# A change to a kernel

A Trainium2 kernel in Tile. Each change is traced through the code before it is run; then its result is given, and at the end why.

## The inputs

From the reference program:

~~~python
D_MODEL = 1024
BATCH = 1
SEQ = 1024
DEPTH = 1
GRID_W = 64
CTX_LEN = 256
N_FOURIER_GROUPS = 4
FOURIER_GROUP_W = 128
FOURIER_W = N_FOURIER_GROUPS * FOURIER_GROUP_W
N_HEADS = 8
QK_NOPE = 64
QK_ROPE = 32
HEAD_QK = QK_NOPE + QK_ROPE
V_DIM = 64
Q_LORA = 256
KV_LORA = 128
MLA_W = N_HEADS * V_DIM
N_BRANCH = 2
D_FF = 4 * D_MODEL
D_IN = FOURIER_W + Q_LORA + KV_LORA + QK_ROPE + N_BRANCH * D_MODEL
ROPE_THETA = 10000.0
Q_BLOCK = 128
EPS = 1e-6
kernel_name = "hybrid_fourier_mla_dit_block"
_drawn_inputs = setup_inputs
def setup_inputs(seed: int = 0) -> dict:
    key = jax.random.key(seed)
    ks = jax.random.split(key, 24)
    D, L = D_MODEL, DEPTH
    def w(k, shape, fan_in, mult=1.0):
        return jax.random.normal(k, shape, jnp.float32) * (mult * fan_in ** -0.5)
    def gain(k, shape):
        return 1.0 + 0.05 * jax.random.normal(k, shape, jnp.float32)
    return {
        "x": jax.random.normal(ks[0], (BATCH, SEQ, D), jnp.float32),
        "c": jax.random.normal(ks[1], (BATCH, D), jnp.float32),
        "ctx": jax.random.normal(ks[2], (BATCH, CTX_LEN, D), jnp.float32),
        "c_ctx": jax.random.normal(ks[3], (D,), jnp.float32),
        "ada_w": w(ks[4], (L, D, 6 * D), D, 0.5),
        "ada_b": 0.02 * jax.random.normal(ks[5], (L, 6 * D), jnp.float32),
        "norm1_g": gain(ks[6], (L, D)),
        "norm2_g": gain(ks[7], (L, D)),
        "w_in": w(ks[8], (L, D, D_IN), D),
        "b_gate": 0.02 * jax.random.normal(ks[9], (L, N_BRANCH * D), jnp.float32),
        "w_fourier": w(ks[10], (L, FOURIER_W, D), FOURIER_W),
        "q_norm_g": gain(ks[11], (L, Q_LORA)),
        "w_qb": w(ks[12], (L, Q_LORA, N_HEADS * HEAD_QK), Q_LORA),
        "kv_norm_g": gain(ks[13], (L, KV_LORA)),
        "w_kvb": w(ks[14], (L, KV_LORA, N_HEADS * (QK_NOPE + V_DIM)), KV_LORA),
        "q_gain": gain(ks[15], (L, HEAD_QK)),
        "k_gain": gain(ks[16], (L, HEAD_QK)),
        "w_mla_o": w(ks[17], (L, MLA_W, D), MLA_W),
        "w_out": w(ks[18], (L, D, D), D),
        "w_up": w(ks[19], (L, D, D_FF), D),
        "w_down": w(ks[20], (L, D_FF, D), D_FF),
    }
def setup_inputs(seed=0):
    import zlib
    import numpy as np
    out = dict(_drawn_inputs(seed))
    spreads = {}
    factors = {'ctx': 8.0,
     'c_ctx': 6.662,
     'norm1_g': 7.972,
     'b_gate': 23.109,
     'q_norm_g': 8.0,
     'w_qb': 3.945,
     'kv_norm_g': 8.0,
     'q_gain': 8.0,
     'k_gain': 8.0,
     'norm2_g': 4.965}
    for name, (base, spread) in spreads.items():
        noise = np.random.default_rng([zlib.crc32(name.encode()), seed]).standard_normal(out[name].shape)
        drawn = base * np.exp(spread * noise) if base else spread * noise
        out[name] = __import__('jax').numpy.asarray(drawn.astype(out[name].dtype))
    for name, factor in factors.items():
        out[name] = (out[name] * factor).astype(out[name].dtype)
    return out
~~~

## The kernel

This version passes the check below.

~~~python
import math
from contextlib import ExitStack, nullcontext
import concourse.bass as bass
import concourse.tile as tile
from concourse import mybir
from concourse._compat import with_exitstack
from concourse.masks import make_identity
F32 = mybir.dt.float32
F32R = mybir.dt.float32r
F16 = mybir.dt.float16
BF16 = mybir.dt.bfloat16
I32 = mybir.dt.int32
AF = mybir.ActivationFunctionType
ALU = mybir.AluOpType
AX = mybir.AxisListType
P = 128
T = 1024
HF = 512
NC_ = 256
KB = 8
NH = 8
EPS = 1e-6
ADAB, N1G, N2G, BG, QNG, KVNG, QG, KG, KN = 0, 48, 56, 64, 80, 82, 83, 84, 85
LN_PS = 14.0 * math.log(2.0)
@with_exitstack
def hybrid_layer_kernel(ctx, tc, xT, ctxT, cvec, cctx, adaw, smalls, w_in4, w_in, w_qb, w_kvk, w_kvv, w_fo, w_f64,
                        w_mo, w_out, w_up, w_dn, tab, cch, sch, cpos, spos, alt, out):
    nc = tc.nc
    cst = ctx.enter_context(tc.tile_pool(name="cst", bufs=1))
    heap = ctx.enter_context(tc.tile_pool(name="heap", bufs=1))
    ps = ctx.enter_context(tc.tile_pool(name="ps", bufs=1, space=bass.MemoryType.PSUM))
    dp = ctx.enter_context(tc.tile_pool(name="dp", bufs=1, space=bass.MemoryType.DRAM))
    cnt = [0]
    def nm(s):
        cnt[0] += 1
        return f"{s}{cnt[0]}"
    def U(shape=(P, HF), dt=F32):
        return heap.tile(list(shape), dt, name=nm("u"), tag="u", bufs=58)
    def Tm(shape=(P, HF), dt=F32):
        return heap.tile(list(shape), dt, name=nm("t"), tag="t", bufs=8)
    def AB(shape, dt=F32):
        return heap.tile(list(shape), dt, name=nm("ab"), tag="ab", bufs=5)
    PB = {"p0": 2, "p1": 2, "p2": 2, "p4": 2}
    CYC = ["p0", "p1", "p2", "p4"]
    cyc = [0]
    def PS(tag=None, shape=(P, HF)):
        if tag is None:
            tag = CYC[cyc[0] % 4]
            cyc[0] += 1
        return ps.tile(list(shape), F32, name=nm("ps"), tag=tag, bufs=PB[tag])
    def D(shape, dt=F32):
        return dp.tile(list(shape), dt, name=nm("d"))
    def f32(ap):
        return ap.bitcast(F32)
    def mm(o, l, r, start, stop):
        return nc.tensor.matmul(o, lhsT=l, rhs=r, start=start, stop=stop)
    def mm3(o, trip, start=True, stop=True):
        n = len(trip)
        m0 = None
        for i, (lh, ll, rh, rl) in enumerate(trip):
            m = mm(o, lh, rh, start and i == 0, False)
            m0 = m0 or m
            mm(o, lh, rl, False, False)
            mm(o, ll, rh, False, stop and i == n - 1)
        return m0.ins
    def tt(o, a, b, op, eng=None):
        (eng or nc.vector).tensor_tensor(out=o, in0=a, in1=b, op=op)
    def stt(o, a, s, b, op0, op1):
        nc.vector.scalar_tensor_tensor(out=o, in0=a, scalar=s, in1=b, op0=op0, op1=op1)
    def act(o, i, f, **k):
        nc.scalar.activation(out=o, in_=i, func=f, **k)
    def split(src, h, l, eng=None):
        act(h, src, AF.Copy)
        tt(l, src, f32(h), ALU.subtract, eng)
    def wsplit(src, rows=P, cols=T, eng=None):
        raw = heap.tile([rows, cols], F32, name=nm("wr"), tag="wr", bufs=2)
        nc.sync.dma_start(out=raw, in_=src)
        h = heap.tile([rows, cols], F32R, name=nm("wh"), tag="wh", bufs=3)
        l = heap.tile([rows, cols], F32R, name=nm("wl"), tag="wl", bufs=3)
        split(raw, h, l, eng)
        return h, l
    def rchain(pin, inv, rows, n, mk):
        v = mk((rows, n))
        nc.vector.tensor_scalar(out=v, in0=pin, scalar1=inv, scalar2=EPS, op0=ALU.mult, op1=ALU.add)
        y = mk((rows, n))
        act(y, v, AF.Abs_reciprocal_sqrt)
        s = mk((rows, n))
        act(s, y, AF.Square)
        stt(v, v, -0.5, s, ALU.mult, ALU.mult)
        stt(s, v, 1.5, y, ALU.add, ALU.mult)
        return s
    sm = cst.tile([P, 86], F32, name="sm")
    nc.sync.dma_start(out=sm, in_=smalls)
    ones = cst.tile([P, P], F32, name="ones")
    nc.vector.memset(ones, 1.0)
    onesr = cst.tile([P, P], F32R, name="onesr")
    act(onesr, ones, AF.Copy)
    ident = cst.tile([P, P], F32, name="ident")
    make_identity(nc, ident)
    adam = cst.tile([P, 48], F32, name="adam")
    adac = cst.tile([P, 16], F32, name="adac")
    ax = cst.tile([P, 8], F32, name="ax")
    ac = cst.tile([P, 8], F32, name="ac")
    ax2 = cst.tile([P, 8], F32, name="ax2")
    g1h = cst.tile([P, 8], F32, name="g1h")
    bg2 = cst.tile([P, 16], F32, name="bg2")
    nc.vector.tensor_scalar_mul(out=bg2, in0=sm[:, BG:BG + 16], scalar1=0.5)
    qgs = cst.tile([P, 1], F32, name="qgs")
    nc.vector.tensor_scalar_mul(out=qgs, in0=sm[:, QG:QG + 1], scalar1=96.0 ** -0.5)
    lnps = cst.tile([P, 1], F32, name="lnps")
    nc.vector.memset(lnps, LN_PS)
    selq = cst.tile([P, 15], F32, name="selq")
    nc.vector.memset(selq, 0.0)
    nc.vector.memset(selq[:, 7:8], 1.0)
    selk = cst.tile([P, 14], F32, name="selk")
    nc.vector.memset(selk, 0.0)
    nc.vector.memset(selk[0:64, 6:7], 1.0)
    nc.vector.memset(selk[64:128, 7:8], 1.0)
    def ada(sil, blk, col, mk="wr"):
        bias = sm[:, ADAB + blk:ADAB + blk + 1]
        if mk == "u":
            for i in range(2):
                raw = U()
                nc.sync.dma_start(out=raw, in_=adaw[blk][:, i * HF:(i + 1) * HF])
                junk = Tm((P, HF), BF16)
                nc.vector.tensor_tensor_reduce(out=junk, in0=raw, in1=sil[i], scale=1.0,
                                               scalar=col if i else bias, op0=ALU.mult, op1=ALU.add, accum_out=col)
            return
        raw = AB((P, T)) if mk == "ab" else heap.tile([P, T], F32, name=nm("wr"), tag="wr", bufs=2)
        nc.sync.dma_start(out=raw, in_=adaw[blk])
        junk = Tm((P, T), BF16)
        nc.vector.tensor_tensor_reduce(out=junk, in0=raw, in1=sil, scale=1.0, scalar=bias,
                                       op0=ALU.mult, op1=ALU.add, accum_out=col)
    def stats_mm(o, sqs):
        for i, s in enumerate(sqs):
            mm(o, ones, s, i == 0, i == len(sqs) - 1)
    def modul(xk, a, R, b, h, l, n=HF, pool=False):
        t = Tm((P, n))
        stt(t, xk, a, R, ALU.mult, ALU.mult)
        if pool:
            act(t, t, AF.Identity, bias=b)
            split(t, h, l, nc.gpsimd)
            return
        act(h, t, AF.Identity, bias=b)
        stt(l, t, b, f32(h), ALU.add, ALU.subtract)
    gate_d = [[D([P, HF]) for _ in range(2)] for _ in range(16)]
    wq_d = [[D([96, HF]) for _ in range(2)] for _ in range(NH)]
    CN = [HF, HF, NC_]
    wk_d = [[D([P, CN[c]]) for c in range(3)] for _ in range(4)]
    kro_d = [D([32, CN[c]]) for c in range(3)]
    rq_d = [D([8, HF]) for _ in range(2)]
    rk_d = [D([8, CN[c]]) for c in range(3)]
    p_d = [D([P, 514]) for _ in range(2)] + [D([4, 514])]
    q_d = [D([P, HF]) for _ in range(2)]
    sil = heap.tile([P, T], F32, name="sil", tag="sil", bufs=1)
    nc.sync.dma_start(out=sil, in_=cvec.broadcast_to([P, T]))
    act(sil, sil, AF.Silu)
    silc = U(), U()
    hxh = [[None, None] for _ in range(KB)]
    hxl = [[None, None] for _ in range(KB)]
    def x_load(half, k):
        x = U()
        nc.sync.dma_start(out=x, in_=xT[k][:, half * HF:(half + 1) * HF])
        return x
    def x_sq(pst, x, j):
        sq = [Tm(), Tm()]
        for i in range(2):
            act(sq[i], x[i], AF.Square)
        tt(sq[0], sq[0], sq[1], ALU.add)
        mm(pst, ones, sq[0], j == 0, j == KB // 2 - 1)
    def hx_make(k, half, pool):
        h, l = U(dt=F32R), U(dt=F32R)
        modul(xs[half][k], ax[:, k:k + 1], R01[half], adam[:, k:k + 1], h, l, pool=pool)
        hxh[k][half], hxl[k][half] = h, l
    def ada1(k):
        ada(sil, 8 + k, adam[:, 8 + k:9 + k], "ab")
        stt(ax[:, k:k + 1], adam[:, 8 + k:9 + k], 1.0, sm[:, N1G + k:N1G + k + 1], ALU.add, ALU.mult)
        ada(sil, k, adam[:, k:k + 1], "ab")
    wk8 = []
    wpair = [None]
    def wk_load(k):
        raw = Tm()
        nc.sync.dma_start(out=raw, in_=w_in4[k])
        if k < 6:
            if k % 2 == 0:
                wpair[0] = (heap.tile([P, 2, HF], F32R, name=nm("wh"), tag="wh", bufs=3),
                            heap.tile([P, 2, HF], F32R, name=nm("wl"), tag="wl", bufs=3))
            h, l = wpair[0][0][:, k % 2], wpair[0][1][:, k % 2]
        else:
            h, l = U(dt=F32R), U(dt=F32R)
        split(raw, h, l, nc.gpsimd)
        wk8.append((h, l))
    xs, R01 = [[], []], []
    for half in range(2):
        pst = PS("p2")
        for j in range(KB // 2):
            xs[half] += [x_load(half, 2 * j), x_load(half, 2 * j + 1)]
            x_sq(pst, xs[half][2 * j:2 * j + 2], j)
            if j == 1 and half == 0:
                for i in range(2):
                    nc.sync.dma_start(out=silc[i], in_=cctx[:, i * HF:(i + 1) * HF].broadcast_to([P, HF]))
                    act(silc[i], silc[i], AF.Silu)
            if j == 3:
                ada1(half)
                wk_load(half)
        R01.append(rchain(pst, 1.0 / T, P, HF, U))
    acc4 = [[PS(t) for t in ("p0", "p1", "p2", "p4")] for _ in range(2)]
    for k in range(KB):
        if k + 2 < KB:
            ada1(k + 2)
            wk_load(k + 2)
        for half in range(2):
            hx_make(k, half, half == 0)
        for b in range(4):
            wh, wl = wk8[k]
            for half in range(2):
                mm3(acc4[half][b], [(wh[:, b * P:(b + 1) * P], wl[:, b * P:(b + 1) * P], hxh[k][half], hxl[k][half])],
                    k == 0, k == KB - 1)
    def wlist(w):
        return [w[0][:, k * P:(k + 1) * P] for k in range(KB)], [w[1][:, k * P:(k + 1) * P] for k in range(KB)]
    def blk_mm(o, w, ah, al):
        wh, wl = w if isinstance(w[0], list) else wlist(w)
        mm3(o, [(wh[k], wl[k], ah[k], al[k]) for k in range(len(ah))])
    hx_h = [[hxh[k][hf] for k in range(KB)] for hf in range(2)]
    hx_l = [[hxl[k][hf] for k in range(KB)] for hf in range(2)]
    kvl_h, kvl_l = [None] * 3, [None] * 3
    ql_h = [[None] * 2, [None] * 2]
    ql_l = [[None] * 2, [None] * 2]
    krsq = [None] * 3
    def copy_out(pt, n, mk):
        raw = mk((P, n))
        act(raw, pt[:, :n], AF.Copy)
        return raw
    def kv_evac(raw, c):
        n = CN[c]
        sq = Tm((P, n))
        act(sq, raw, AF.Square)
        pst = PS("p0")
        mm(pst[:, :n], ones, sq, True, True)
        R = rchain(pst[:, :n], 1.0 / P, P, n, Tm)
        stt(raw, raw, sm[:, KVNG:KVNG + 1], R, ALU.mult, ALU.mult)
        kvl_h[c], kvl_l[c] = U((P, n), F32R), U((P, n), F32R)
        split(raw, kvl_h[c], kvl_l[c])
    def kr_evac(pt, c):
        n = CN[c]
        sq = U((P, n))
        act(sq[64:96], pt[64:96, :n], AF.Square)
        krsq[c] = sq
        o = Tm((P, n))
        if c < 2:
            t2 = Tm((P, n))
            tb = Tm()
            nc.sync.dma_start(out=tb, in_=tab[:, c * HF:(c + 1) * HF])
            stt(o[64:96], pt[64:96, :n], sm[64:96, KG:KG + 1], tb[64:96], ALU.mult, ALU.mult)
            stt(t2[64:96], pt[96:128, :n], sm[96:128, KG:KG + 1], tb[96:128], ALU.mult, ALU.mult)
            tt(o[64:96], o[64:96], t2[64:96], ALU.add)
        else:
            nc.vector.tensor_scalar_mul(out=o[64:96], in0=pt[64:96, :n], scalar1=sm[64:96, KG:KG + 1])
        nc.sync.dma_start(out=kro_d[c], in_=o[64:96])
    def ql_evac(pts, c):
        raws, sqs = pts, []
        for raw in raws:
            sq = Tm()
            act(sq, raw, AF.Square)
            sqs.append(sq)
        pst = PS("p0")
        stats_mm(pst, sqs)
        R = rchain(pst, 1.0 / 256, P, HF, Tm)
        for i in range(2):
            stt(raws[i], raws[i], sm[:, QNG + i:QNG + i + 1], R, ALU.mult, ALU.mult)
            ql_h[c][i], ql_l[c][i] = U(dt=F32R), U(dt=F32R)
            split(raws[i], ql_h[c][i], ql_l[c][i])
    kvr = [copy_out(acc4[c][0], HF, U) for c in range(2)]
    for c in range(2):
        kr_evac(acc4[c][1], c)
    qlr = [[copy_out(p, HF, U) for p in acc4[c][2:4]] for c in range(2)]
    for c in range(2):
        kv_evac(kvr[c], c)
        ql_evac(qlr[c], c)
    ccht = cst.tile([P, 65], F32, name="ccht")
    nc.sync.dma_start(out=ccht, in_=cch)
    scht = cst.tile([P, 64], F32, name="scht")
    nc.sync.dma_start(out=scht, in_=sch)
    Ah, Al = AB((P, 4, 260), F32R), AB((P, 4, 260), F32R)
    Bh, Bl = AB((P, 4, 256), F32R), AB((P, 4, 256), F32R)
    a5 = U((1, 2, 260), F32R)
    gcyc = [0]
    def gtag():
        gcyc[0] += 1
        return ("p0", "p1")[gcyc[0] % 2]
    def f_group(g):
        w = wsplit(w_in[4 + g])
        pts = []
        for hf in (1, 0):
            p = PS(gtag())
            blk_mm(p, w, hx_h[hf], hx_l[hf])
            pts.append(p)
            if hf == 1:
                f1 = Tm()
                act(f1, p, AF.Copy)
        p0 = pts[1]
        fe, fo = Tm(), Tm()
        act(fe[:, 0:1], p0[:, 0:1], AF.Copy)
        nc.gpsimd.memset(fo[:, 0:1], 0.0)
        tt(fe[:, 1:], p0[:, 1:], f1[:, 1:], ALU.add)
        tt(fo[:, 1:], p0[:, 1:], f1[:, 1:], ALU.subtract)
        pa, pb = PS("p2"), PS("p2")
        pav = pa[:, 0:260].rearrange("p (n c) -> p n c", c=65)
        pbv = pb[:, 0:256].rearrange("p (n c) -> p n c", c=64)
        p5 = PS("p1")
        mm(p5[0:1, 0:65], f1[:, 0:1], ccht, True, True)
        for n in range(4):
            mm(pav[:, n], fe[:, n * P:(n + 1) * P], ccht, True, True)
            mm(pbv[:, n], fo[:, n * P:(n + 1) * P], scht, True, True)
        for o, i in ((Ah[:, :, g * 64:(g + 1) * 64], pav[:, :, 0:64]), (Ah[:, :, 256 + g:257 + g], pav[:, :, 64:65]),
                     (Bh[:, :, g * 64:(g + 1) * 64], pbv),
                     (a5[:, 0, g * 64:(g + 1) * 64], p5[0:1, 0:64]), (a5[:, 0, 256 + g:257 + g], p5[0:1, 64:65])):
            act(o, i, AF.Copy)
        for o, i, h in ((Al[:, :, g * 64:(g + 1) * 64], pav[:, :, 0:64], Ah[:, :, g * 64:(g + 1) * 64]),
                        (Al[:, :, 256 + g:257 + g], pav[:, :, 64:65], Ah[:, :, 256 + g:257 + g]),
                        (Bl[:, :, g * 64:(g + 1) * 64], pbv, Bh[:, :, g * 64:(g + 1) * 64]),
                        (a5[:, 1, g * 64:(g + 1) * 64], p5[0:1, 0:64], a5[:, 0, g * 64:(g + 1) * 64]),
                        (a5[:, 1, 256 + g:257 + g], p5[0:1, 64:65], a5[:, 0, 256 + g:257 + g])):
            tt(o, i, f32(h), ALU.subtract)
    def gate_run(ids):
        seq = [(i, hf) for i in ids[:-2] for hf in range(2)] + [(i, hf) for hf in range(2) for i in ids[-2:]]
        ws = {ids[0]: wlist(wsplit(w_in[8 + ids[0]]))}
        for n, (i, hf) in enumerate(seq):
            for j in seq[n + 1:n + 2] + seq[n + 2:n + 3] * (seq[n + 1:n + 2] != [] and seq[n + 1][1] == 1):
                if j[0] not in ws:
                    ws[j[0]] = wlist(wsplit(w_in[8 + j[0]]))
            w = ws[i]
            p = PS("p4")
            for k in range(KB):
                mm3(p, [(w[0][k], w[1][k], hx_h[hf][k], hx_l[hf][k])], k == 0, k == KB - 1)
                if k < KB - 1:
                    yield
            g = heap.tile([P, HF], F32, name=nm("g"), tag="g", bufs=1)
            act(g, p, AF.Tanh, scale=0.5, bias=bg2[:, i:i + 1])
            nc.sync.dma_start(out=gate_d[i][hf], in_=g)
            yield
    def gate(i, after=(None, None)):
        w = wsplit(w_in[8 + i])
        for hf in range(2):
            p = PS("p4")
            with (tc.issue_after(after[hf]) if after[hf] is not None else nullcontext()):
                blk_mm(p, w, hx_h[hf], hx_l[hf])
            g = heap.tile([P, HF], F32, name=nm("g"), tag="g", bufs=1)
            act(g, p, AF.Tanh, scale=0.5, bias=bg2[:, i:i + 1])
            nc.sync.dma_start(out=gate_d[i][hf], in_=g)
    def dft_c():
        th, tl = [], []
        for n in range(4):
            raw = Tm((P, 514))
            nc.sync.dma_start(out=raw, in_=cpos[n])
            h, l = U((P, 514), F32R), U((P, 514), F32R)
            split(raw, h, l)
            th.append(h)
            tl.append(l)
        raw = Tm((1, 514))
        nc.sync.dma_start(out=raw, in_=alt)
        ar = Tm((1, 514), F32R)
        act(ar, raw, AF.Copy)
        for m, (lo, hi) in enumerate(((0, 128), (128, 256), (256, 260))):
            M = hi - lo
            s = Tm((M, 514))
            for c0, c1 in ((0, 258), (258, 514)):
                p = PS("p2")
                o = p[0:M, 0:c1 - c0]
                mm3(o, [(Ah[:, n, lo:hi], Al[:, n, lo:hi], th[n][:, c0:c1], tl[n][:, c0:c1]) for n in range(4)],
                    True, False)
                mm(o, a5[:, 0, lo:hi], ar[:, c0:c1], False, False)
                mm(o, a5[:, 1, lo:hi], ar[:, c0:c1], False, True)
                act(s[:, c0:c1], o, AF.Copy)
            nc.sync.dma_start(out=p_d[m], in_=s)
    def dft_s():
        th, tl = [], []
        for n in range(4):
            raw = Tm()
            nc.sync.dma_start(out=raw, in_=spos[n])
            h, l = U((P, HF), F32R), U((P, HF), F32R)
            split(raw, h, l)
            th.append(h)
            tl.append(l)
        for m in range(2):
            p = PS("p2")
            mm3(p, [(Bh[:, n, m * P:(m + 1) * P], Bl[:, n, m * P:(m + 1) * P], th[n], tl[n]) for n in range(4)])
            s = Tm()
            act(s, p, AF.Copy)
            nc.sync.dma_start(out=q_d[m], in_=s)
    def context():
        for k in range(KB):
            ada(silc, 8 + k, adac[:, 8 + k:9 + k], "u")
            stt(ac[:, k:k + 1], adac[:, 8 + k:9 + k], 1.0, sm[:, N1G + k:N1G + k + 1], ALU.add, ALU.mult)
            ada(silc, k, adac[:, k:k + 1], "u")
            yield
        cr = []
        pst = PS("p0")
        for j in range(4):
            c = U((P, 2, NC_))
            for i in range(2):
                nc.sync.dma_start(out=c[:, i], in_=ctxT[2 * j + i])
            cr.append(c)
            sq = Tm((P, 2, NC_))
            act(sq, c, AF.Square)
            for i in range(2):
                mm(pst[:, :NC_], ones, sq[:, i], j == 0 and i == 0, j == 3 and i == 1)
        R = rchain(pst[:, :NC_], 1.0 / T, P, NC_, Tm)
        yield
        hch, hcl = [], []
        for j in range(4):
            h, l = U((P, 2, NC_), F32R), U((P, 2, NC_), F32R)
            for i in range(2):
                k = 2 * j + i
                modul(cr[j][:, i], ac[:, k:k + 1], R, adac[:, k:k + 1], h[:, i], l[:, i], NC_)
                hch.append(h[:, i])
                hcl.append(l[:, i])
        for b, ev in ((0, kv_evac), (1, kr_evac)):
            w = wsplit(w_in[b])
            p = PS("p2")
            blk_mm(p[:, :NC_], w, hch, hcl)
            ev(copy_out(p, NC_, Tm) if ev is kv_evac else p, 2)
            yield
    VT = [None] * 5
    inv8 = cst.tile([P, 8], F32, name="inv8")
    def kv_prep():
        wv = Tm()
        nc.sync.dma_start(out=wv, in_=w_kvv)
        sq = Tm()
        act(sq, wv, AF.Square, scale=sm[:, KVNG:KVNG + 1])
        s8 = cst.tile([P, 8], F32, name="s8")
        nc.vector.tensor_reduce(out=s8, in_=sq.rearrange("p (h d) -> p h d", d=64), op=ALU.add, axis=AX.X)
        p8 = PS("p0")
        mm(p8[:, 0:8], ones, s8, True, True)
        nc.vector.tensor_scalar(out=s8, in0=p8[:, 0:8], scalar1=float(P), scalar2=1e-30, op0=ALU.mult, op1=ALU.max)
        act(s8, s8, AF.Sqrt)
        nc.vector.tensor_single_scalar(out=inv8.bitcast(I32), in_=s8.bitcast(I32), scalar=0x7F800000,
                                       op=ALU.bitwise_and)
        nc.vector.reciprocal(out=s8, in_=inv8)
        nc.vector.tensor_scalar_mul(out=s8, in0=s8, scalar1=2.0 ** 14)
        nc.vector.tensor_scalar_mul(out=inv8, in0=inv8, scalar1=2.0 ** -14)
        tt(wv.rearrange("p (h d) -> p h d", d=64), wv.rearrange("p (h d) -> p h d", d=64),
           s8.unsqueeze(2).broadcast_to([P, 8, 64]), ALU.mult)
        wvh, wvl = U(dt=F32R), U(dt=F32R)
        split(wv, wvh, wvl)
        wk = Tm()
        nc.sync.dma_start(out=wk, in_=w_kvk)
        wkh, wkl = U(dt=F32R), U(dt=F32R)
        split(wk, wkh, wkl)
        yield
        for j in range(5):
            VT[j] = AB((P, 2, 8, 129), F16)
            nc.gpsimd.memset(VT[j][:, :, :, 64:65], 1.0)
            for i in range(2):
                tb = 2 * j + i
                c, o = tb // 4, (tb % 4) * P
                p = PS("p2")
                mm3(p, [(kvl_h[c][:, o:o + P], kvl_l[c][:, o:o + P], wvh, wvl),])
                pv = p.rearrange("p (h d) -> p h d", d=64)
                act(VT[j][:, i, :, 0:64], pv, AF.Copy)
                tt(VT[j][:, i, :, 65:129], pv, VT[j][:, i, :, 0:64], ALU.subtract)
            yield
        for c in range(3):
            n = CN[c]
            pst = PS("p0")
            mm(pst[0:8, :n], ones[64:96, 0:8], krsq[c][64:96, :], True, False)
            for pr in range(4):
                p = PS("p2")
                mm3(p[:, :n], [(wkh[:, pr * P:(pr + 1) * P], wkl[:, pr * P:(pr + 1) * P], kvl_h[c], kvl_l[c])])
                sq = Tm((P, n))
                act(sq, p[:, :n], AF.Square)
                mm(pst[0:8, :n], selk[:, 6 - 2 * pr:14 - 2 * pr], sq, False, pr == 3)
                w = Tm((P, n))
                act(w, p[:, :n], AF.Copy, scale=sm[:, KN:KN + 1])
                nc.sync.dma_start(out=wk_d[pr][c], in_=w)
                if pr % 2 == 1:
                    yield
            r = rchain(pst[0:8, :n], 1.0 / 96, 8, n, Tm)
            nc.sync.dma_start(out=rk_d[c], in_=r)
    qmarks = []
    def q_prep():
        wqh, wql = [], []
        for i in range(4):
            raw = Tm()
            nc.sync.dma_start(out=raw, in_=w_qb[i])
            h, l = U(dt=F32R), U(dt=F32R)
            split(raw, h, l)
            wqh.append(h)
            wql.append(l)
        yield
        for c in range(2):
            pst = PS("p0")
            tb = Tm()
            nc.sync.dma_start(out=tb, in_=tab[:, c * HF:(c + 1) * HF])
            for h in range(NH):
                p = PS("p2")
                trip = []
                for kb in range(2):
                    o = (h % 2) * 256 + kb * P
                    trip.append((wqh[h // 2][:, o:o + P], wql[h // 2][:, o:o + P], ql_h[c][kb], ql_l[c][kb]))
                qmarks.append(mm3(p, trip))
                sq = Tm()
                act(sq[0:96], p[0:96], AF.Square)
                mm(pst[0:8], selq[0:96, 7 - h:15 - h], sq[0:96], h == 0, h == NH - 1)
                w = Tm()
                stt(w[0:96], p[0:96], qgs[0:96], tb[0:96], ALU.mult, ALU.mult)
                t2 = Tm()
                stt(t2[64:96], p[96:128], qgs[96:128], tb[96:128], ALU.mult, ALU.mult)
                tt(w[64:96], w[64:96], t2[64:96], ALU.add, nc.gpsimd)
                nc.sync.dma_start(out=wq_d[h][c], in_=w[0:96])
                yield
            r = rchain(pst[0:8], 1.0 / 96, 8, HF, Tm)
            nc.sync.dma_start(out=rq_d[c], in_=r)
            yield c
    def ada_rest(b0, b1):
        for blk in range(b0, b1):
            col = adam[:, blk:blk + 1]
            if blk % 3 == 0:
                pr = cst.tile([P, 2], F32, name="pr", bufs=2)
                for i in range(2):
                    raw = U()
                    nc.sync.dma_start(out=raw, in_=adaw[blk][:, i * HF:(i + 1) * HF])
                    tt(raw, raw, sil[:, i * HF:(i + 1) * HF], ALU.mult, nc.gpsimd)
                    act(raw, raw, AF.Copy, accum_out=pr[:, i:i + 1])
                stt(col, pr[:, 0:1], sm[:, ADAB + blk:ADAB + blk + 1], pr[:, 1:2], ALU.add, ALU.add)
            else:
                ada([sil[:, i * HF:(i + 1) * HF] for i in range(2)], blk, col, "u")
            yield
    cx = context()
    for g in range(4):
        f_group(g)
        next(cx)
        next(cx)
    for _ in cx:
        pass
    ag = ada_rest(16, 40)
    dft_c()
    for _ in range(4):
        next(ag)
    dft_s()
    for _ in kv_prep():
        next(ag, None)
    khs = [[U((97, CN[c]), F32R) for c in range(3)] for _ in range(2)]
    kls = [[U((108, 514), F32R) for c in range(3)] for _ in range(2)]
    for a in range(2):
        for c in range(3):
            for o in range(0, CN[c], P):
                act(khs[a][c][96:97, o:o + P], ones[96:97, :], AF.Copy)
    qhs = [[None, None] for _ in range(NH)]
    qls = [[None, None] for _ in range(NH)]
    nid = cst.tile([P, P], F32, name="nid")
    nc.vector.tensor_scalar_mul(out=nid, in0=ident, scalar1=-1.0)
    def khats(h):
        kh, kl = khs[h % 2], kls[h % 2]
        for c in range(3):
            n = CN[c]
            w = Tm((96, n))
            nc.sync.dma_start(out=w[0:64], in_=wk_d[h // 2][c][(h % 2) * 64:(h % 2) * 64 + 64, :])
            nc.sync.dma_start(out=w[64:96], in_=kro_d[c])
            r = Tm((96, n))
            nc.sync.dma_start(out=r, in_=rk_d[c][h:h + 1, :].broadcast_to([96, n]))
            tt(w, w, r, ALU.mult, nc.gpsimd)
            act(kh[c][0:96], w, AF.Copy)
            tt(kl[c][0:96, 0:n], w, f32(kh[c][0:96]), ALU.subtract)
            yield
    def qhats(h, c):
        w = Tm((96, HF))
        nc.sync.dma_start(out=w, in_=wq_d[h][c])
        r = Tm((96, HF))
        nc.sync.dma_start(out=r, in_=rq_d[c][h:h + 1, :].broadcast_to([96, HF]))
        tt(w, w, r, ALU.mult, nc.gpsimd)
        qhs[h][c] = U((97, HF), F32R)
        qls[h][c] = U((96, HF), F32R)
        act(qhs[h][c][0:96], w, AF.Copy)
        tt(qls[h][c], w, f32(qhs[h][c][0:96]), ALU.subtract)
        yield
    def smax(h, c):
        kh = khs[h % 2]
        mx = cst.tile([P, 4, 3], F32, name="mx", bufs=2)
        for qb in range(4):
            for kc in range(3):
                n = CN[kc]
                p = PS("p0")
                mm(p[:, :n], qhs[h][c][0:96, qb * P:(qb + 1) * P], kh[kc][0:96], True, True)
                nc.vector.reduce_max(out=mx[:, qb, kc:kc + 1], in_=p[:, :n], axis=AX.X)
                yield
        m4 = cst.tile([P, 4], F32, name="m4", bufs=2)
        nc.vector.reduce_max(out=m4, in_=mx, axis=AX.X)
        dg = Tm((P, 4, P), F32R)
        tt(dg, nid.unsqueeze(1).broadcast_to([P, 4, P]), m4.unsqueeze(2).broadcast_to([P, 4, P]), ALU.mult)
        yield
        yield
        p = PS("p0")
        mm(p, onesr, dg.rearrange("p a b -> p (a b)"), True, True)
        act(qhs[h][c][96:97, :], p[96:97, :], AF.Copy)
        yield
    FH = 6
    def prepared():
        for h in range(NH):
            for c in range(2):
                if c == 0:
                    yield from khats(h)
                yield from qhats(h, c)
                yield from smax(h, c)
            if h == FH:
                yield from fmap_prep()
    Ph, Pl, Qh, Ql = [], [], [], []
    def fmap_prep():
        for src, n, hs, ls in ((p_d[0], 514, Ph, Pl), (p_d[1], 514, Ph, Pl), (q_d[0], HF, Qh, Ql),
                               (q_d[1], HF, Qh, Ql)):
            raw = Tm((P, n))
            nc.sync.dma_start(out=raw, in_=src)
            h, l = U((P, n), F32R), U((P, n), F32R)
            split(raw, h, l)
            hs.append(h)
            ls.append(l)
            yield
    def stack(src, n, lo, o):
        raw, h, all_ = Tm((4, n)), Tm((4, n), F32R), Tm((108, n))
        nc.sync.dma_start(out=raw, in_=src)
        for i in range(3):
            if i != lo:
                nc.sync.dma_start(out=all_[96 + 4 * i:100 + 4 * i], in_=src)
        split(raw, h, raw)
        yield
        nc.sync.dma_start(out=all_[96 + 4 * lo:100 + 4 * lo], in_=raw)
        act(o[96:108, 0:n], all_[96:108], AF.Copy)
    P4 = kls[0][2]
    W4 = kls[0][0:2]
    def stacks():
        yield from stack(p_d[2], 514, 1, P4)
        yield
        for i in range(2):
            yield from stack(w_f64[:, i * HF:(i + 1) * HF], HF, 2, W4[i])
            yield
    att = [None, None]
    at_d = [[D([P, HF]) for _ in range(2)] for _ in range(4)]
    attTh = [[None, None] for _ in range(4)]
    attTl = [[None, None] for _ in range(4)]
    ei = [0]
    marks = []
    def score(h, c, kb):
        kh, kl = khs[h % 2], kls[h % 2]
        kc, o = kb // 4, (kb % 4) * P
        p = PS("p1")
        m = mm(p, kh[kc][0:97, o:o + P], qhs[h][c][0:97], True, False)
        if kb in (0, 5):
            marks.append(m.ins)
        mm(p, kh[kc][0:96, o:o + P], qls[h][c], False, False)
        mm(p, kl[kc][0:96, o:o + P], qhs[h][c][0:96], False, True)
        p32 = Tm()
        pp = heap.tile([P, 2, HF], F16, name=nm("pp"), tag="pp", bufs=5)
        i = ei[0]
        ei[0] += 1
        if i % 4:
            act(pp[:, 0], p, AF.Exp, bias=lnps)
        act(p32, p, AF.Exp, bias=lnps)
        if i % 4 == 0:
            nc.vector.tensor_copy(out=pp[:, 0], in_=p32)
        tt(pp[:, 1], p32, pp[:, 0], ALU.subtract, nc.vector if i % 3 == 0 else nc.gpsimd)
        return pp
    pvs = {}
    later = [None]
    def weigh(h, c, kb, pp, lo):
        if kb == 0 and not lo:
            pvs[h, c] = [PS("p2", (P, 2, 256)) for _ in range(2)]
        for qb in range(4):
            o_ = pvs[h, c][qb // 2][:, qb % 2]
            v = VT[kb // 2][:, kb % 2, h]
            if lo:
                mm(o_[:, 0:65], pp[:, 1, qb * P:(qb + 1) * P], v[:, 0:65], False, kb == 9 and qb % 2 == 1)
            else:
                mm(o_[:, 0:129], pp[:, 0, qb * P:(qb + 1) * P], v, kb == 0 and qb % 2 == 0, False)
        if not (lo and kb == 9):
            return
        pv = pvs.pop((h, c))
        if h % 2 == 0:
            att[c] = U((P, 4, P))
        for j in range(2):
            rs = cst.tile([P, 2, 1], F32, name="rs", bufs=2)
            nc.vector.reciprocal(out=rs, in_=pv[j][:, :, 64:65])
            nc.vector.tensor_scalar_mul(out=rs, in0=rs, scalar1=inv8[:, h:h + 1])
            o12 = Tm((P, 2, 2, 64))
            o1, o2 = o12[:, 0], o12[:, 1]
            tt(o2, pv[j][:, :, 65:129], rs.broadcast_to([P, 2, 64]), ALU.mult)
            tt(o1, pv[j][:, :, 0:64], rs.broadcast_to([P, 2, 64]), ALU.mult)
            tt(att[c][:, 2 * j:2 * j + 2, (h % 2) * 64:(h % 2) * 64 + 64], o1, o2, ALU.add,
               nc.vector if h == NH - 1 else nc.gpsimd)
        if h % 2 == 1:
            later[0] = (h // 2, c)
    def att_tr(cb, c):
        p = PS("p0")
        for qb in range(4):
            nc.tensor.transpose(out=p[:, qb * P:(qb + 1) * P], in_=att[c][:, qb, :], identity=ident)
        if cb == 3:
            attTh[cb][c], attTl[cb][c] = U(dt=F32R), U(dt=F32R)
            split(p, attTh[cb][c], attTl[cb][c])
            return
        o = Tm()
        nc.vector.tensor_copy(out=o, in_=p)
        nc.sync.dma_start(out=at_d[cb][c], in_=o)
    side = prepared()
    done = [0]
    def advance(n):
        while done[0] < n:
            done[0] += 1
            next(side, None)
    NB, NQ = 5, 4
    GS, GE = 0, 134
    c_ = 0
    st = stacks()
    for i, m in enumerate(q_prep()):
        if i % 2 == 1:
            next(st, None)
        if m == 0:
            c_ = i
        if i % 2 == 0:
            next(ag, None)
        if c_ and i > c_ + 1:
            advance((i - c_ - 1) * 2)
    advance(19)
    wf = [None] * 4
    def wf_load(dp_):
        raw = heap.tile([P, 2, 512], F32, name=nm("wr"), tag="wr", bufs=2)
        nc.sync.dma_start(out=raw, in_=w_fo[dp_].rearrange("p (a c) -> p a c", a=2))
        weh = heap.tile([P, 2, 512], F32R, name=nm("wh"), tag="wh", bufs=3)
        wel = heap.tile([P, 2, 512], F32R, name=nm("wl"), tag="wl", bufs=3)
        for i, op in enumerate((ALU.add, ALU.subtract)):
            s = Tm()
            tt(s, raw[:, 0], raw[:, 1], op, nc.gpsimd)
            split(s, weh[:, i], wel[:, i])
        wf[dp_] = weh, wel
    yfs = [None] * KB
    def fmap_run():
        wf_load(0)
        for d in range(KB):
            weh, wel = wf[d // 2]
            w0 = (d % 2) * 256
            if d % 2 == 0 and d < 6:
                wf_load(d // 2 + 1)
            us = Tm((P, 514))
            for c0, c1 in ((0, 258), (258, 514)):
                p = PS("p4")
                o = p[:, 0:c1 - c0]
                for m in range(2):
                    mm3(o, [(weh[:, 0, w0 + m * P:w0 + (m + 1) * P], wel[:, 0, w0 + m * P:w0 + (m + 1) * P],
                             Ph[m][:, c0:c1], Pl[m][:, c0:c1])], m == 0, False)
                    yield
                mm(o, W4[d // 4][96:108, (d % 4) * P:(d % 4 + 1) * P], P4[96:108, c0:c1], False, True)
                act(us[:, c0:c1], o, AF.Copy)
                yield
            pvv = PS("p4")
            for m in range(2):
                mm3(pvv, [(weh[:, 1, w0 + m * P:w0 + (m + 1) * P], wel[:, 1, w0 + m * P:w0 + (m + 1) * P],
                           Qh[m], Ql[m])], m == 0, m == 1)
                if m == 0:
                    yield
            vs = Tm()
            act(vs, pvv, AF.Copy)
            yf = [U(), U()]
            tt(yf[0], us[:, 0:512], pvv, ALU.subtract)
            tt(yf[1][:, 1:], us[:, 1:512], vs[:, 1:], ALU.add, nc.gpsimd)
            nc.vector.tensor_copy(out=yf[1][:, 0:1], in_=us[:, 512:513])
            for c in range(2):
                tf = Tm()
                nc.sync.dma_start(out=tf, in_=gate_d[d][c])
                stt(yf[c], tf, 1.0, yf[c], ALU.add, ALU.mult)
            yfs[d] = yf
            yield
    qm = [qmarks[min(15, 4 * i // 2)] for i in range(2 * NQ)]
    gm = [None] * (2 * NB) + qm
    for i in range(NB + NQ):
        gate(i, gm[2 * i:2 * i + 2])
    gates = gate_run(list(range(NB + NQ, 16)))
    ngate = (16 - NB - NQ) * 16
    gdone = 0
    fm = fmap_run()
    FS, FE = 136, 186
    fdone = 0
    steps = [(h, c, kb) for h in range(NH) for c in range(2) for kb in range(10)]
    pps = {}
    NS = len(steps)
    def hi(n):
        if 0 <= n < NS:
            weigh(*steps[n], pps[n], False)
    def lo(n):
        if 0 <= n < NS:
            weigh(*steps[n], pps.pop(n), True)
    def fill(a, e, tot, n, done):
        return max(0, min(tot, -(-(n + 1 - a) * tot // (e - a))) - done)
    with tc.manual_schedule(engines={mybir.EngineType.PE}):
        for n in range(NS + 2):
            j = n % 10
            if n < NS:
                pps[n] = score(*steps[n])
            want = 19 + (36 * (n + 1) + 19) // 20 + min(8, n + 1)
            advance((want + done[0]) // 2)
            if j == 3:
                lo(n - 3)
            if j != 2:
                lo(n - 2)
            fills = fill(GS, GE, ngate, n, gdone)
            gdone += fills
            for _ in range(fills):
                next(gates, None)
            fills = fill(FS, FE, 64, n, fdone)
            fdone += fills
            for _ in range(fills):
                next(fm, None)
            if j == 2:
                hi(n - 2)
            if j != 1:
                hi(n - 1)
            if j == 4 and later[0]:
                att_tr(*later[0])
                later[0] = None
            advance(want)
    att_tr(*later[0])
    for _ in side:
        pass
    atn = 0
    def at_load():
        nonlocal atn
        cb, c = atn // 2, atn % 2
        atn += 1
        raw = U()
        nc.sync.dma_start(out=raw, in_=at_d[cb][c])
        attTh[cb][c], attTl[cb][c] = U(dt=F32R), U(dt=F32R)
        split(raw, attTh[cb][c], attTl[cb][c])
    for _ in ag:
        pass
    stt(ax2, adam[:, 32:40], 1.0, sm[:, N2G:N2G + 8], ALU.add, ALU.mult)
    nc.vector.tensor_scalar_mul(out=g1h, in0=adam[:, 16:24], scalar1=0.5)
    for i, _ in enumerate(fm):
        if i % 3 == 2 and atn < 6:
            at_load()
    while atn < 6:
        at_load()
    yh = [[None, None] for _ in range(KB)]
    yl = [[None, None] for _ in range(KB)]
    for d in range(KB):
        if d % 2 == 0:
            wo = wsplit(w_mo[d // 2])
        w0 = (d % 2) * 512
        for c in range(2):
            tf = yfs[d][c]
            ta = Tm()
            nc.sync.dma_start(out=ta, in_=gate_d[8 + d][c])
            pa = PS()
            mm3(pa, [(wo[0][:, w0 + kb * P:w0 + (kb + 1) * P], wo[1][:, w0 + kb * P:w0 + (kb + 1) * P],
                      attTh[kb][c], attTl[kb][c]) for kb in range(4)])
            stt(ta, ta, 1.0, pa, ALU.add, ALU.mult)
            tt(tf, tf, ta, ALU.add)
            yh[d][c], yl[d][c] = U(dt=F32R), U(dt=F32R)
            split(tf, yh[d][c], yl[d][c])
    x1 = [[None, None] for _ in range(KB)]
    h2h = [[None] * KB, [None] * KB]
    h2l = [[None] * KB, [None] * KB]
    def out_proj(c):
        ss = AB((P, HF))
        for d in range(KB):
            w = wsplit(w_out[d])
            p = PS()
            blk_mm(p, w, [yh[k][c] for k in range(KB)], [yl[k][c] for k in range(KB)])
            xr = Tm()
            nc.sync.dma_start(out=xr, in_=xT[d][:, c * HF:(c + 1) * HF])
            x1[d][c] = U()
            stt(x1[d][c], p, g1h[:, d:d + 1], xr, ALU.mult, ALU.add)
            if d == 0:
                act(ss, x1[d][c], AF.Square)
            else:
                sq = Tm()
                act(sq, x1[d][c], AF.Square)
                tt(ss, ss, sq, ALU.add, nc.gpsimd if d < 6 else nc.vector)
        pst = PS()
        mm(pst, ones, ss, True, True)
        R = rchain(pst, 1.0 / T, P, HF, lambda s: AB(s))
        return R
    def h2_make(c, R):
        for k in range(KB):
            h, l = U(dt=F32R), U(dt=F32R)
            modul(x1[k][c], ax2[:, k:k + 1], R, adam[:, 24 + k:25 + k], h, l)
            h2h[c][k], h2l[c][k] = h, l
    for c in range(2):
        R = out_proj(c)
        h2_make(c, R)
    for _ in ada_rest(40, 48):
        pass
    CH = 4
    for f0 in range(0, 32, CH):
        hh = [[None, None] for _ in range(CH)]
        hl = [None] * CH
        for f in range(CH):
            w = wsplit(w_up[f0 + f])
            hl[f] = AB((P, 2, HF), F32R)
            for c in range(2):
                p = PS()
                blk_mm(p, w, h2h[c], h2l[c])
                r = Tm()
                act(r, p, AF.Relu)
                s = Tm()
                tt(s, r, r, ALU.mult)
                hh[f][c] = U(dt=F32R)
                split(s, hh[f][c], hl[f][:, c])
        for dq in range(4):
            w = wsplit(w_dn[f0 // CH * 4 + dq])
            for dd in range(2):
                d = 2 * dq + dd
                for c in range(2):
                    p = PS()
                    mm3(p, [(w[0][:, f * 256 + dd * P:f * 256 + (dd + 1) * P],
                             w[1][:, f * 256 + dd * P:f * 256 + (dd + 1) * P], hh[f][c], hl[f][:, c])
                            for f in range(CH)])
                    stt(x1[d][c], p, adam[:, 40 + d:41 + d], x1[d][c], ALU.mult, ALU.add)
                    if f0 == 32 - CH:
                        nc.sync.dma_start(out=out[d][:, c * HF:(c + 1) * HF], in_=x1[d][c])
def _layout(i):
    import numpy as np
    f = np.float32
    a = {k: np.asarray(v) for k, v in i.items()}
    perm = np.concatenate([np.arange(513), np.arange(1023, 512, -1)])
    rot = np.concatenate([np.arange(8, 16), np.arange(0, 8), np.arange(24, 32), np.arange(16, 24)])
    sign = np.repeat(np.array([-1.0, 1.0, -1.0, 1.0]), 8)
    o = {}
    o["xT"] = a["x"][0].T[:, perm].reshape(8, 128, 1024)
    o["ctxT"] = a["ctx"][0].T.reshape(8, 128, 256)
    o["cvec"] = a["c"].reshape(1, 1024)
    o["cctx"] = a["c_ctx"].reshape(1, 1024)
    o["adaw"] = a["ada_w"][0].T.reshape(48, 128, 1024)
    def cols(v):
        return v.reshape(-1, 128).T
    def gcol(g):
        return np.concatenate([g, g[64:][rot]]).reshape(128, 1)
    o["smalls"] = np.concatenate([
        cols(a["ada_b"][0]), cols(a["norm1_g"][0]), cols(a["norm2_g"][0]), cols(a["b_gate"][0]),
        cols(a["q_norm_g"][0]), cols(a["kv_norm_g"][0]), gcol(a["q_gain"][0]), gcol(a["k_gain"][0]),
        np.concatenate([a["k_gain"][0][:64]] * 2).reshape(128, 1)], axis=1)
    w = a["w_in"][0]
    kr = w[:, 896:928]
    blocks = [w[:, 768:896], np.concatenate([np.zeros((1024, 64), f), kr, kr[:, rot]], axis=1), w[:, 512:640],
              w[:, 640:768]] + [w[:, 128 * g:128 * g + 128] for g in range(4)] + \
             [w[:, 928 + 128 * g:1056 + 128 * g] for g in range(16)]
    def tiles(bl):
        return np.stack([b.reshape(-1, 128, b.shape[1]).transpose(1, 0, 2).reshape(128, -1) for b in bl])
    o["w_in"] = tiles(blocks)
    o["w_in4"] = o["w_in"][:4].reshape(4, 128, 8, 128).transpose(2, 1, 0, 3).reshape(8, 128, 512)
    q = a["w_qb"][0].reshape(256, 8, 96)
    q = np.concatenate([q, q[:, :, 64:][:, :, rot]], axis=2)
    q = q.reshape(2, 128, 4, 2, 128).transpose(2, 1, 3, 0, 4)
    o["w_qb"] = q.reshape(4, 128, 512)
    kvb = a["w_kvb"][0].reshape(128, 8, 128)
    o["w_kvk"] = kvb[:, :, :64].reshape(128, 512)
    o["w_kvv"] = kvb[:, :, 64:].reshape(128, 512)
    wf = a["w_fourier"][0].reshape(4, 128, 1024)
    wa = wf[:, :64].reshape(256, 1024)
    wb = np.concatenate([np.zeros((4, 1, 1024), f), wf[:, :64:-1]], axis=1).reshape(256, 1024)
    ab = np.stack([wa, wb]).reshape(2, 2, 128, 4, 2, 128)
    o["w_fo"] = ab.transpose(3, 2, 0, 4, 1, 5).reshape(4, 128, 1024)
    o["w_f64"] = wf[:, 64]
    mo = a["w_mla_o"][0].reshape(4, 128, 4, 2, 128)
    o["w_mo"] = mo.transpose(2, 1, 3, 0, 4).reshape(4, 128, 1024)
    o["w_out"] = tiles([a["w_out"][0][:, 128 * d:128 * d + 128] for d in range(8)])
    o["w_up"] = tiles([a["w_up"][0][:, 128 * d:128 * d + 128] for d in range(32)])
    dn = a["w_down"][0].reshape(8, 4, 128, 4, 256)
    o["w_dn"] = dn.transpose(0, 3, 2, 1, 4).reshape(32, 128, 1024)
    row = np.repeat(np.arange(16, dtype=f), 64)
    col = np.tile(np.arange(64, dtype=f), 16)
    fr = (f(10000.0) ** (-np.arange(8, dtype=f) / f(8))).astype(f)
    ar, acl = row[:, None] * fr[None], col[:, None] * fr[None]
    ang = np.concatenate([ar, ar, acl, acl], axis=1).astype(np.float64)
    o["tab"] = np.concatenate([np.ones((64, 1024)), np.cos(ang).T, np.sin(ang).T * sign[:, None]])[:, perm].astype(f)
    c = np.arange(128)
    s = 1.0 / math.sqrt(1024 * 128)
    o["cch"] = (np.cos(2 * np.pi * ((c[:, None] * np.arange(65)) % 128) / 128) * s).astype(f)
    o["sch"] = (np.sin(2 * np.pi * ((c[:, None] * np.arange(64)) % 128) / 128) * s).astype(f)
    n = np.arange(512)
    cp = np.zeros((512, 514))
    cp[:, :513] = np.cos(2 * np.pi * ((n[:, None] * np.arange(513)) % 1024) / 1024)
    o["cpos"] = cp.astype(f).reshape(4, 128, 514)
    o["spos"] = np.sin(2 * np.pi * ((n[:, None] * n) % 1024) / 1024).astype(f).reshape(4, 128, 512)
    al = np.zeros((1, 514), f)
    al[0, :513] = 1.0 - 2.0 * (np.arange(513) % 2)
    o["alt"] = al
    return {k: np.ascontiguousarray(v) for k, v in o.items()}, perm
_NAMES = ["xT", "ctxT", "cvec", "cctx", "adaw", "smalls", "w_in4", "w_in", "w_qb", "w_kvk", "w_kvv", "w_fo", "w_f64", "w_mo",
          "w_out", "w_up", "w_dn", "tab", "cch", "sch", "cpos", "spos", "alt"]
def kernel(**inputs):
    import numpy as _np
    import concourse.bacc as _bacc
    import concourse.tile as _tile
    from concourse import mybir as _mybir
    from concourse.bass_utils import run_bass_kernel_spmd as _run
    laid, perm = _layout(inputs)
    nc = _bacc.Bacc("TRN2", target_bir_lowering=False, num_devices=1)
    arrays, args = {}, []
    for name in _NAMES:
        a = laid[name]
        arrays[f"in_{name}_dram"] = a
        args.append(nc.dram_tensor(f"in_{name}_dram", a.shape, _mybir.dt.from_np(a.dtype), kind="ExternalInput").ap())
    args.append(nc.dram_tensor("out_0_dram", (8, 128, 1024), _mybir.dt.float32, kind="ExternalOutput").ap())
    with _tile.TileContext(nc) as tc:
        hybrid_layer_kernel(tc, *args)
    r = _run(nc, [arrays], core_ids=[0])
    got = _np.asarray(r.results[0]["out_0_dram"]).reshape(1024, 1024)
    res = _np.empty((1, 1024, 1024), got.dtype)
    res[0, perm] = got.T
    return res
~~~

## The check

Each version is built for the chip and then run in the instruction-level simulator with its race detector on. The run must end, and the outputs must be finite and agree with the reference within bounds. A version can fail by a data race, a semaphore race, a deadlock, NaN or inf, wrong values, a read of memory that it has not written, or a refusal by the build. The simulator fills memory that was never written with NaN and refuses most reads of bytes that still belong to an earlier tile. Tile gives a tile its slot at its first write; tiles of one tag take their slots in the order in which the code first writes them, while other ready work may be reordered; a deadlock over slots is found when the kernel is built.

## Change 1, to the kernel above

~~~diff
--- before.py
+++ after.py
@@ -550,30 +550,29 @@
     qls = [[None, None] for _ in range(NH)]
     nid = cst.tile([P, P], F32, name="nid")
     nc.vector.tensor_scalar_mul(out=nid, in0=ident, scalar1=-1.0)
-    def khats(h):
+    def khats(h, c):
         kh, kl = khs[h % 2], kls[h % 2]
-        for c in range(3):
-            n = CN[c]
-            w = Tm((96, n))
-            nc.sync.dma_start(out=w[0:64], in_=wk_d[h // 2][c][(h % 2) * 64:(h % 2) * 64 + 64, :])
-            nc.sync.dma_start(out=w[64:96], in_=kro_d[c])
-            r = Tm((96, n))
-            nc.sync.dma_start(out=r, in_=rk_d[c][h:h + 1, :].broadcast_to([96, n]))
-            tt(w, w, r, ALU.mult, nc.gpsimd)
-            act(kh[c][0:96], w, AF.Copy)
-            tt(kl[c][0:96, 0:n], w, f32(kh[c][0:96]), ALU.subtract)
-            yield
+        n = CN[c]
+        w = Tm((96, n))
+        nc.sync.dma_start(out=w[0:64], in_=wk_d[h // 2][c][(h % 2) * 64:(h % 2) * 64 + 64, :])
+        nc.sync.dma_start(out=w[64:96], in_=kro_d[c])
+        r = Tm((96, n))
+        nc.sync.dma_start(out=r, in_=rk_d[c][h:h + 1, :].broadcast_to([96, n]))
+        yield
+        tt(w, w, r, ALU.mult, nc.gpsimd)
+        act(kh[c][0:96], w, AF.Copy)
+        tt(kl[c][0:96, 0:n], w, f32(kh[c][0:96]), ALU.subtract)
     def qhats(h, c):
         w = Tm((96, HF))
         nc.sync.dma_start(out=w, in_=wq_d[h][c])
         r = Tm((96, HF))
         nc.sync.dma_start(out=r, in_=rq_d[c][h:h + 1, :].broadcast_to([96, HF]))
+        yield
         tt(w, w, r, ALU.mult, nc.gpsimd)
         qhs[h][c] = U((97, HF), F32R)
         qls[h][c] = U((96, HF), F32R)
         act(qhs[h][c][0:96], w, AF.Copy)
         tt(qls[h][c], w, f32(qhs[h][c][0:96]), ALU.subtract)
-        yield
     def smax(h, c):
         kh = khs[h % 2]
         mx = cst.tile([P, 4, 3], F32, name="mx", bufs=2)
@@ -583,27 +582,16 @@
                 p = PS("p0")
                 mm(p[:, :n], qhs[h][c][0:96, qb * P:(qb + 1) * P], kh[kc][0:96], True, True)
                 nc.vector.reduce_max(out=mx[:, qb, kc:kc + 1], in_=p[:, :n], axis=AX.X)
-                yield
+                if qb < 3 or kc < 2:
+                    yield
         m4 = cst.tile([P, 4], F32, name="m4", bufs=2)
         nc.vector.reduce_max(out=m4, in_=mx, axis=AX.X)
         dg = Tm((P, 4, P), F32R)
         tt(dg, nid.unsqueeze(1).broadcast_to([P, 4, P]), m4.unsqueeze(2).broadcast_to([P, 4, P]), ALU.mult)
         yield
-        yield
         p = PS("p0")
         mm(p, onesr, dg.rearrange("p a b -> p (a b)"), True, True)
         act(qhs[h][c][96:97, :], p[96:97, :], AF.Copy)
-        yield
-    FH = 6
-    def prepared():
-        for h in range(NH):
-            for c in range(2):
-                if c == 0:
-                    yield from khats(h)
-                yield from qhats(h, c)
-                yield from smax(h, c)
-            if h == FH:
-                yield from fmap_prep()
     Ph, Pl, Qh, Ql = [], [], [], []
     def fmap_prep():
         for src, n, hs, ls in ((p_d[0], 514, Ph, Pl), (p_d[1], 514, Ph, Pl), (q_d[0], HF, Qh, Ql),
@@ -699,12 +687,25 @@
         o = Tm()
         nc.vector.tensor_copy(out=o, in_=p)
         nc.sync.dma_start(out=at_d[cb][c], in_=o)
-    side = prepared()
-    done = [0]
-    def advance(n):
-        while done[0] < n:
-            done[0] += 1
-            next(side, None)
+    FP = 124
+    events = []
+    for h in range(NH):
+        t0 = 20 * (h - 1)
+        for c, ts in ((None, (0, 2)), (0, (0.2, 2.2)), (1, (0.4, 3)), (2, (1.5, 4))):
+            g = qhats(h, 0) if c is None else khats(h, c)
+            events += [(t0 + t, len(events) + i, g) for i, t in enumerate(ts)]
+        g = qhats(h, 1)
+        events += [(t0 + t, len(events) + i, g) for i, t in enumerate((9, 11))]
+        for c in range(2):
+            g = smax(h, c)
+            ts = [t0 + 6 + 9 * c + 0.75 * i for i in range(12)]
+            events += [(t, len(events) + i, g) for i, t in enumerate(ts + [ts[-1] + 2])]
+    g = fmap_prep()
+    events += [(FP + 1.5 * i, len(events) + i, g) for i in range(4)]
+    events.sort(reverse=True, key=lambda e: e[:2])
+    def advance(t):
+        while events and events[-1][0] <= t:
+            next(events.pop()[2], None)
     NB, NQ = 5, 4
     GS, GE = 0, 134
     c_ = 0
@@ -717,8 +718,8 @@
         if i % 2 == 0:
             next(ag, None)
         if c_ and i > c_ + 1:
-            advance((i - c_ - 1) * 2)
-    advance(19)
+            advance(-20 + 2.4 * (i - c_ - 1))
+    advance(-0.01)
     wf = [None] * 4
     def wf_load(dp_):
         raw = heap.tile([P, 2, 512], F32, name=nm("wr"), tag="wr", bufs=2)
@@ -793,8 +794,7 @@
             j = n % 10
             if n < NS:
                 pps[n] = score(*steps[n])
-            want = 19 + (36 * (n + 1) + 19) // 20 + min(8, n + 1)
-            advance((want + done[0]) // 2)
+            advance(n + 0.3)
             if j == 3:
                 lo(n - 3)
             if j != 2:
@@ -814,10 +814,8 @@
             if j == 4 and later[0]:
                 att_tr(*later[0])
                 later[0] = None
-            advance(want)
+            advance(n + 0.99)
     att_tr(*later[0])
-    for _ in side:
-        pass
     atn = 0
     def at_load():
         nonlocal atn
~~~

### Trace

1. Hunks in order.
- `khats(h, c)`: one key chunk per generator, with its yield now between the three DMAs (`w`, `r`, tag "t", 8 slots) and the compute that writes `khs[h%2][c]`, `kls[h%2][c]`.
- `qhats`: the yield moves to after the DMAs; `qhs`, `qls` (tag "u", 58 slots) are made in segment 2.
- `smax`: 11 yields in the loop and one after `dg` (tag "t"); the last segment writes `qhs[h][c][96:97]` through PSUM tag "p0". `prepared` and `FH` go.
- An event list with `t0 = 20*(h-1)` and `FP = 124`; `advance(t)` pops by time.
- The `q_prep` loop calls `advance(-20 + 2.4*(i-c_-1))`, then `advance(-0.01)`.
- The main loop calls `advance(n+0.3)` and `advance(n+0.99)`; the drain of `side` goes.

2. Events against segments. `khats` and `qhats` have 1 yield, 2 segments, 2 events. `smax` has 12 yields, 13 segments and 12+1 events. `fmap_prep` has 4 yields with all work before each, and 4 events. The counts agree.

3. Order inside one head, as offsets from t0. q(h,0) runs at 0 and 2; k0 at 0.2, 2.2; k1 at 0.4, 3; k2 at 1.5, 4; `smax(h,0)` at 6 to 14.25, last segment 16.25; q(h,1) at 9, 11; `smax(h,1)` at 15 to 23.25, last segment 25.25. `smax(h,0)` finds `kh[0..2]` written by 4 and `qhs[h][0]` by 2; `smax(h,1)` finds `qhs[h][1]` from 11. `score(h,0,0)` is at offset 20, after row 96 at 16.25; `score(h,1,0)` is at 30, after 25.25. The latest event is 120+25.25 = 145.25, below 161.99, so the removed drain leaves nothing unrun.

4. Is `khs[h%2]` overwritten too early? Head h-2 scores in steps 20h-40 to 20h-21 and ends `smax` at 20h-34.75. The first write for head h is at 20h-17.8, later than both.

5. Prologue. `q_prep` yields: i=0 weights, 1..8 heads of c=0, i=9 `yield 0` (`c_ = 9`), 10..17 heads of c=1, i=18 `yield 1`. Times: i=11 -17.6, 12 -15.2, 13 -12.8, 14 -10.4, 15 -8.0, 16 -5.6, 17 -3.2, 18 -0.8. For h=0, t0 = -20. q(0,0) loads at i=11, after `rq_d[0]` (written before i=9). The load of q(0,1) is at -11, so it runs at i=14 and executes `nc.sync.dma_start(out=r, in_=rq_d[c][h:h + 1, :]...)` with c=1. The only writer is `nc.sync.dma_start(out=rq_d[c], in_=r)` just before `yield c`, which for c=1 is reached at i=18. The read is traced four iterations before the write. In the passing code, i=17 gave `advance(14)` and i=18 `advance(16)`; `qhats(0,1)` was side step 20 (3 + 1 + 15 = 19 before it), so it ran in the main loop, after the write. Dependencies follow trace order, so this read has no writer to wait on, and the later write is held behind it. `r` loads bytes of `rq_d[1]` row 0 that nothing has written. `wq_d[0][1]` is written at i=10, so `w` is sound. This fault stands on every schedule that builds.

6. Where that value goes. At -9 (i=16), `tt(w, w, r, ALU.mult, nc.gpsimd)` carries the NaN fill into `qhs[0][1]`, `qls[0][1]`, then into scores, `att`, and the columns of half 1 in the output.

7. Tag "t" in the prologue. `tb = Tm()` is held through all eight heads of c=1, and each iteration writes `sq`, `w`, `t2`. At i=11 the loads hold q (2), k0 (2), k1 (2), k2 at -18.5 (2); q's compute at -18 and k0's at -17.8 fall in the same call. Peak: `tb` plus 8 tiles gives 9 at -18.5, before any compute at -18. First writes follow code order: q.w, q.r, k0.w, k0.r, k1.w, k1.r, k2.w take seven slots beside `tb`; k2.r needs one more. `tb` frees only after i=17. q.r frees after the GpSimd multiply at -18, which depends on its two DMAs alone, and Tile may run that ready work first. q.w also needs two "u" slots, but q.r does not. A tile from `stacks` can also be live: `next(st)` at i=9 is the fifth call (1 P4 load, 3 P4 finish, 5 W0 load, 7 finish, 9 W1 load, 11 finish), so at i=11 all finish before `advance`. The slot for k2.r appears without a cycle.

8. `kls[0]` and the stacks. `W4 = kls[0][0:2]` and `P4` use rows 96:108, while `khats` writes `[0:96, 0:n]`. The rows are disjoint, and those lines are unchanged.

9. Tag "p0" (2 slots) in the prologue. `pst` for c=1 holds one slot from i=10 to 18, and `smax(0,0)` cycles the other from -14; each `p` of its loop is released by its own `reduce_max`, and the last `p` by its `act` copy. `smax(0,1)` starts at -5 (i=17) and alternates the same way. No wait closes on itself.

10. Main loop, tag "t". At n=20(h-1), loads of q and k0 (0.3) and k1 (0.99) hold 6 tiles; `score` at n+1 writes `p32` as the seventh; k2 at 1.5 takes the eighth and wants a ninth. `dg` of `smax(h-1,1)` comes at offset 3.25, and `o12` of `weigh` at j=1. The ninth slot comes from `p32`, whose readers are vector or GpSimd work behind its score matmuls, already traced. At n+2, `p32` must wait for a free slot while 8 are held; q.r frees by the multiply at offset 2, traced later but on GpSimd with only DMA inputs, and only PE is under `manual_schedule`. At j=1, `lo(n-2)` with kb=9 writes two `o12` tiles before k2, each released by its own add. From n=136 `fmap_run` holds `us` across yields, but the last head's loads end at 124. Pressure is tight; a build deadlock is possible, and no certain cycle follows from the printed lines.

11. `mx` and `m4` have 2 slots; `smax(h,0)` frees `mx` at 14.25 and `smax(h,1)` starts at 15. `fmap_prep` runs at 124 to 128.5, before `fmap_run` at FS=136, so `Ph`, `Pl`, `Qh`, `Ql` are filled. Tag "u" gains these 8 tiles about where the old code made them, after head 6; the total cannot be formed exactly.

12. Weighing. The read of `rq_d[1]` before its write (step 5) is certain; a slot deadlock at build (step 10) is only possible. The bytes belong to a DRAM tile never written under that name at that point, so the forecast is a read of unwritten memory, with NaN in the output as the form it takes if the DMA itself is let through, and a deadlock third.

Verdict before the run: it reads memory that it has not written, or goes out of bounds (chance of passing: 3 in 100).

### Result

The version produced NaN or inf.

~~~text
NonfiniteError: d65_160 has 49152 nan elements, 100%
~~~

## Trying a fix

Step 5 found this fault. The tile `d65_160` is `rq_d[1]`, the 65th name counted from `gate_d`, and its 49152 NaN elements are the 96 x 512 broadcast that `qhats(0, 1)` loads into `r` at i=14, before q_prep writes the row.

~~~diff
--- before.py
+++ after.py
@@ -719,5 +719,5 @@
             next(ag, None)
         if c_ and i > c_ + 1:
-            advance(-20 + 2.4 * (i - c_ - 1))
+            advance(-18.6 + (i - c_ - 1))
     advance(-0.01)
     wf = [None] * 4
~~~

The times become -17.6 at i=11, as before, then rise by 1 to -11.6 at i=17 and -10.6 at i=18. The load at -11 is therefore traced after `rq_d[1]` is written, and `advance(-0.01)` finishes head 0 before the first score. After i=11 tb and at most four key tiles hold tag "t" across iterations, which leaves three of its 8 slots to the work tiles. The changed order could still disturb slots in the tight main loop or uncover a fault behind the NaN, but passing is the likelier outcome. Chance of passing: 84 in 100.

The patched version passed the check.

The run confirms that with `rq_d[1]` written first the NaN is gone in simulation, and the build that the slots still fit; the patched version was not run on a chip. It cures the fault. It gives up some prologue overlap: `smax(0, 0)` starts at i=15 rather than i=13, and the compute of `qhats(0, 1)` and all of `smax(0, 1)` follow `q_prep`. Moving the event time of that load, with `smax(0, 1)` behind it, is another place. The statement above that `advance(-0.01)` finishes head 0 before the first score is false for half 1: the events of `smax(0, 1)` run from -5 to 5.25, so the later ones fall in the main loop. That is early enough, because `score(0, 1, 0)` is at n=10.

## Why change 1 failed

The rule comes from the code and the check's statement: a read traced before its writer gets no dependency on it, and unwritten memory holds NaN. What protected the read before was the pace of the `q_prep` loop: up to i=17 it had asked for at most `advance(14)`, and `qhats(0, 1)` was side step 20. The event list dropped that margin and let event times decide.

A chip would be harmed too (not run): head 0, half 1 would be scaled by stale DRAM bytes.

The trace in hindsight. Step 5 decided it, with the right cause. The run reported the NaN fill at that DMA's source, before the output that step 12 named.

Step 6 is false in "At -9 (i=16)": i=15 advances to -8.0, so that segment is traced at i=15. Step 10 is false in "the last head's loads end at 124": `qhats(7, 1)` loads at 129, still before 136.

Steps 7 and 10 rested on a guess at how Tile frees tag "t" slots. The result settles that doubt: the failing version built and ran, and the patched version keeps the main loop's event times.

To carry over. When reads of a DRAM scratch tile are moved in the code, or their pace is changed, work out where each load is traced, and check that the DMA writing the bytes it reads is traced earlier. Here only head 0 has loads inside the `q_prep` loop that writes the tiles.
